# A change to a kernel

A Trainium2 kernel in raw Bass. Each change is traced through the code before it is run; then its result is given, and at the end why.

## The inputs

From the reference program:

~~~python
D_MODEL = 2048
BATCH = 1
SEQ = 512
DEPTH = 1
N_MIXERS = 4
N_SWA = (DEPTH + 3) // N_MIXERS
N_RWKV = (DEPTH + 2) // N_MIXERS
N_MLSTM = (DEPTH + 1) // N_MIXERS
N_FOX = DEPTH // N_MIXERS
SWA_HEAD_DIM = 64
SWA_HEADS = D_MODEL // SWA_HEAD_DIM
SWA_KV_HEADS = SWA_HEADS // 8
SWA_GROUP = SWA_HEADS // SWA_KV_HEADS
SWA_WIDTH = SWA_HEADS * SWA_HEAD_DIM
SWA_KV_WIDTH = SWA_KV_HEADS * SWA_HEAD_DIM
SWA_IN = 2 * SWA_WIDTH + 2 * SWA_KV_WIDTH
SWA_WINDOW = 128
SWA_BLOCK = 128
REL_BUCKETS = 32
REL_MAX_DIST = 128
RWKV_HEAD_DIM = 64
RWKV_HEADS = D_MODEL // RWKV_HEAD_DIM
RWKV_DECAY_LORA = 96
RWKV_AAA_LORA = 96
RWKV_N_MIX = 6
MLSTM_HEADS = 8
MLSTM_V_DIM = D_MODEL // MLSTM_HEADS
MLSTM_QK_DIM = MLSTM_V_DIM // 2
MLSTM_QK_WIDTH = MLSTM_HEADS * MLSTM_QK_DIM
MLSTM_V_WIDTH = MLSTM_HEADS * MLSTM_V_DIM
MLSTM_IN = 2 * MLSTM_QK_WIDTH + 3 * MLSTM_V_WIDTH + 2 * MLSTM_HEADS
MLSTM_CHUNK = 128
FOX_HEAD_DIM = 64
FOX_HEADS = D_MODEL // FOX_HEAD_DIM
FOX_BLOCK = 128
def setup_inputs(seed=0):
    out = dict(first_inputs(seed))
    for name, value in second_inputs(seed + 1).items():
        if name != "x":
            out[name + "_2"] = value
    return out
def setup_inputs(seed=0):
    import zlib
    import numpy as np
    out = dict(_drawn_inputs(seed))
    spreads = {}
    factors = {'swa_norm': 4.766,
     'swa_q_gain': 8.0,
     'swa_k_gain': 8.0,
     'swa_sinks': 8.0,
     'attn_norm_w_2': 4.489,
     'diff_subln_w_2': 7.967,
     'mla_q_norm_w_2': 8.0,
     'mla_kv_norm_w_2': 8.0,
     'final_norm_w_2': 2.865}
    for name, (base, spread) in spreads.items():
        noise = np.random.default_rng([zlib.crc32(name.encode()), seed]).standard_normal(out[name].shape)
        drawn = base * np.exp(spread * noise) if base else spread * noise
        out[name] = __import__('jax').numpy.asarray(drawn.astype(out[name].dtype))
    for name, factor in factors.items():
        out[name] = (out[name] * factor).astype(out[name].dtype)
    return out
~~~

## The kernel

This version passes the check below. Parts that the changes do not touch are left out, as marked.

~~~python
from contextlib import ExitStack
import math
import numpy as np
import concourse.bass as bass
from concourse import mybir
F32 = mybir.dt.float32
F32R = mybir.dt.float32r
ALU = mybir.AluOpType
ACT = mybir.ActivationFunctionType
AX = mybir.AxisListType
P = 128
D = 2048
S = 512
NT = S // P
KC = D // P
# ... lines 16 to 21 left out
GROUP = 8
# ... lines 23 to 27 left out
UNITS = (GROUP // 2) * NT
X_AT = [0, 128, 256, 512, 1024, 1536, 2048]
X_SUMS = [7, 9, 11, 13]
EARLY = 2
BANK_CUT = 272
META = 16
KEYS = S + META
# ... lines 35 to 41 left out
FULL = 96
# ... lines 43 to 46 left out
NU = 16
# ... lines 48 to 52 left out
NTH = {"out1": 0, "k": 1, "v": 2, "out2": 3}
PAIR_COL = {"out1": 512, "k": 1024, "v": 2048, "out2": 512}
SUM_AT = {"out1": 0, "x": 2, "out2": 6}
SUM_SLOT = {}
for slot, of in enumerate((("k", 0), ("out1", 0), ("k", 1), ("k", 2), ("out1", 1), ("out1", 2), ("out1", 3), ("k", 3),
                           *(("v", i) for i in range(4)), *(("out2", i) for i in range(4)))):
# ... lines 59 to 64 stand in the diff
    return (j + 1) * P + META
ALIBI_AT = [sum(width(i) for i in range(j)) for j in range(NT + 1)]
def alibi_distance():
    q = np.arange(P)[:, None]
    tiles = []
# ... lines 70 to 96 left out
def build(nc, a, out):
    with ExitStack() as ctx:
# ... lines 99 to 111 left out
        def sem(name):
            return ctx.enter_context(nc.semaphore(name))
        setA_hi, SETA = place("setA_hi", [P, KC, S], F32R)
        setA_lo = sb("setA_lo", [P, KC, S], F32R)
# ... lines 116 to 126 left out
        w_hi = sb("w_hi", [P, 4, CW], F32R)
        w_lo = sb("w_lo", [P, 4, CW], F32R)
# ... lines 129 to 132 left out
        ident = sb("ident", [P, P])
# ... lines 134 to 160 left out
        pT = sb("pT", [P, 2, 4, P])
# ... lines 162 to 196 left out
        pT2 = over("pT2", [P, 2, S], WORK)
        pTm = over("pTm", [P, 2, P], WORK + 4096)
# ... lines 199 to 259 left out
        acc = [ctx.enter_context(nc.psum_tensor(f"acc{t}", [P, CW], F32)) for t in range(NT)]
        sc2 = ctx.enter_context(nc.psum_tensor("sc2", [P, 2 * CW], F32))
        sc = [sc2[:, 0:CW], sc2[:, CW:2 * CW]]
        turn = [ctx.enter_context(nc.psum_tensor(f"turn{t}", [P, CW], F32)) for t in range(2)]
# ... lines 264 to 272 left out
        sum_d = {c: nc.dram_tensor(f"sum_{c}", (8, P, 4, CW), F32).ap() for c in NTH}
# ... lines 274 to 277 left out
        s_hi, s_lo, s_used = sem("s_hi"), sem("s_lo"), sem("s_used")
        s_acc, s_evac = sem("s_acc"), sem("s_evac")
        s_turned, s_turn_hi, s_turn_lo = sem("s_turned"), sem("s_turn_hi"), sem("s_turn_lo")
# ... lines 281 to 292 left out
        s_tr, s_pT, s_pv, s_o = sem("s_tr"), sem("s_pT"), sem("s_pv"), sem("s_o")
# ... lines 294 to 298 left out
        s_meta_in, s_mturn, s_metaF, s_metaH, s_metaT = (sem("s_" + n) for n in ("meta_in", "mturn", "metaF", "metaH", "metaT"))
        s_meta, s_mtmp, s_mevac, s_mstage, s_mst = (sem("s_" + n) for n in ("meta", "mtmp", "mevac", "mstage", "mst"))
# ... lines 301 to 303 left out
        s_lam, s_alibi, s_fin_w, s_x1in, s_h2, s_fin = (sem("s_" + n) for n in ("lam", "alibi", "fin_w", "x1in", "h2", "fin"))
# ... lines 305 to 311 left out
        s_block, s_sum2, s_sum3, s_sum4 = (sem(f"s_{n}") for n in ("block", "sum2", "sum3", "sum4"))
# ... lines 313 to 316 left out
        class Attend:
            def __init__(self, kind):
                self.mla = kind == "mla"
                self.comps = 1 if self.mla else 2
                self.batches = 3 if self.mla else 2
# ... lines 322 to 329 stand in the diff
        class Link:
            base, n = 0, 0
        link = Link()
        def after(eng, ins):
            link.n += 1
# ... lines 335 to 340 left out
        B, E, kind, number, raw_at, loads = {}, {}, [], [], [], []
        lows, raws, tiles = [0, 0], [0, 0], [0] * 8
        single = set()
        def load(which, n, singly=False):
            slot = len(loads) % 2
# ... lines 346 to 377 left out
        F_LAST = B[35]
        def free_slot(eng, g):
            if g >= 2:
                slot, which, n = loads[g - 2]
# ... lines 382 to 390 left out
        def wait_low(eng, f):
            if kind[f] == SPLIT:
                eng.wait_ge(s_lo, 8 + number[f] + 1)
            elif kind[f] == SUMMED:
                eng.wait_ge(s_wlo, number[f] + 1)
            else:
                eng.wait_ge(s_lastlo, number[f] + 1)
        def w_at(f):
            n = f - F_LAST
            if n < 0 or EARLY_WL <= n < EARLY_WL + 4:
                return w_hi[:, f % 4], w_lo[:, f % 4]
            if n < EARLY_WL:
                return wl_hi[:, n], wl_lo[:, n]
            return we_hi[:, n - 12], we_lo[:, n - 12]
        def raw_of(f):
            if kind[f] is None:
                return wl_raw[:, number[f]]
            slot, i, _ = raw_at[f]
            return w_raw[:, slot, i]
        last_bank = [acc[2], acc[3], turn[0], turn[1]]
# ... lines 411 to 413 left out
            if head == 0:
                return 6 + 2 * b if A.mla else 5 + 3 * b
            return 12 * head + ((2, 5, 7)[b] if A.mla else (2, 5)[b])
        def score_at(u):
            return CW - BANK_CUT if u % NT == NT - 1 else CW * (u % NT % 2)
        def key_blocks(n, low):
# ... lines 420 to 426 stand in the diff
            if m == 0:
                return stage_m0[:, 0:cols]
            return work[0:2 * META, :, 384:512] if m < 3 else stage_m[:, 0:cols]
        def meta_window(unit):
            return metaT[:, unit:unit + FULL // META].rearrange("p a b -> p (a b)")
# ... lines 432 to 436 left out
        def _(sp):
# ... lines 438 to 440 left out
            def small(dst, src):
                sp.dma_start(dst, src).then_inc(s_small, 16)
# ... lines 443 to 448 left out
            def load_chunk(w, col, quads=(0, 1, 2, 3)):
                for rows in quads:
                    slot = next_slot()
                    sp.dma_start(w_raw[:, slot], w[:, rows, :, col:col + CW]).then_inc(s_raw[slot], 16)
            def load_tile(f, src):
                slot, i, _ = raw_at[f]
                free_tile(sp, f)
                sp.dma_start(w_raw[:, slot, i], src).then_inc(s_tile[4 * slot + i], 16)
            def load_pair(c, w):
# ... lines 458 to 482 left out
                for m in range(8):
# ... lines 484 to 486 left out
                    if c == "out2" and m >= 4:
                        q = 2 * (m - 4)
                        sp.wait_ge(s_used, B[c] + FIRST + 4)
# ... lines 490 to 535 left out
            for j in range(1, 3):
                slot = next_slot()
                sp.dma_start(w_raw[:, slot], w_uq[:, :, j * CW:(j + 1) * CW]).then_inc(s_raw[slot], 16)
            for j in range(2):
                slot = next_slot()
                sp.dma_start(w_raw[:, slot, 0:2], w_ukv[:, :, 2 * j * CW:(2 * j + 1) * CW]).then_inc(s_raw[slot], 16)
                sp.dma_start(w_raw[:, slot, 2:4], w_ukv[:, :, (2 * j + 1) * CW:(2 * j + 2) * CW]).then_inc(s_raw_2nd[j], 16)
# ... lines 543 to 560 left out
        def _(pe):
            mm = nc.tensor.matmul
            def project(c, k, t, hi, lo, cols=CW, K=KC, kc=None):
# ... lines 564 to 571 left out
                elif k == 0 and c == 19:
                    if t < 2:
                        pe.wait_ge(s_comb, 8 * NTH["v"] + 7 + t)
                    elif t == 2:
                        pe.wait_ge(s_mevac, 4)
                elif k == 0:
                    pe.wait_ge(s_evac, 4 * E[c] + (t + 2) % 4 + 1 if c == 13 else 4 * E[c] + t + 1)
                rows = slice(t * P, (t + 1) * P)
                kc = k if kc is None else kc
                wh, wl = (w[:, 0:cols] for w in w_at(n))
                mm(acc[t][:, 0:cols], hi[:, kc, rows], wh, start=(k == 0), stop=False)
                mm(acc[t][:, 0:cols], hi[:, kc, rows], wl, start=False, stop=False)
                last = mm(acc[t][:, 0:cols], lo[:, kc, rows], wh, start=False, stop=(k == K - 1))
                if t == (1 if c == 12 else NT - 1):
                    last.then_inc(s_used, 1)
                elif k == K - 1:
# ... lines 588 to 597 stand in the diff
                pe.wait_ge(s_turn_lo, b + 1)
                for t, tile in enumerate(tiles):
                    last = nc.tensor.transpose(turn[bank][:, t * P:(t + 1) * P], tile, ident[:])
                last.then_inc(s_turned, 1)
                return last
            pe.sem_inc(s_used, 4)
            pe.sem_inc(s_tr, EARLY)
            pe.sem_inc(s_pv, EARLY)
            pe.sem_inc(MLA.pv, EARLY)
            pe.sem_inc(DIFF.pv, EARLY)
            pe.wait_ge(s_ident, 2)
            for n in range(WARM):
                mm(sc[1][:, 0:P], ident[:], ident[:], start=True, stop=True)
            for k in range(KC):
                for b in ([0, 1] if k == 0 else [k + 1] if k + 1 < KC else []):
# ... lines 613 to 618 stand in the diff
            pe.wait_ge(s_rel, 1)
            pe.wait_ge(s_small, 80)
            mm(sc[0][0:32, 0:BIAS_W], rel[:], marks[:], start=True, stop=True).then_inc(s_row_ps, 1)
            for k in range(KC):
                for t in range(NT):
                    project(1, k, t, setA_hi, setA_lo)
            def q_turn(g, b):
                if b == 0:
                    pe.wait_ge(s_kdup, g + 1)
                else:
                    pe.wait_ge(s_qn, g + 1)
                pe.wait_ge(s_qT, g * 5 + (b + 1))
                for t in range(NT):
                    tile = k_twice[:, t].rearrange("p a d -> p (a d)") if b == 0 else stage[:, t, (b - 1) * P:b * P]
                    last = nc.tensor.transpose(turn[(b + 1) % 2][:, t * P:(t + 1) * P], tile, ident[:])
                last.then_inc(s_qturn, 1)
            def scores(g, u):
# ... lines 636 to 638 left out
                pe.wait_ge(s_m, g * UNITS + u + EARLY)
# ... lines 640 to 645 left out
            def turn_p(g, u):
                j = u % NT
                pe.wait_ge(s_p, g * UNITS + u + 1)
                if u == 0:
                    pe.wait_ge(s_qT, g * 5 + (4 + 2))
                else:
                    pe.wait_ge(s_pT, g * UNITS + u)
# ... lines 653 to 657 left out
            def values(g, u):
                j = u % NT
                pe.wait_ge(s_pT, g * UNITS + u + 1)
                if u == 0:
                    pe.wait_ge(s_qT, g * 5 + (5 + 2))
                pe.wait_ge(s_o, g * UNITS + u + 1)
                for h in range(2):
                    for c in range(1 if j == 0 else 0, 2):
                        last = mm(o_ps[:, h * HD:(h + 1) * HD], pT[:, u % 2, 2 * h + c], vg[:, j - 1 + c],
                                  start=(c == (1 if j == 0 else 0)), stop=(c == 1))
                last.then_inc(s_pv, 1)
            for g in range(4):
                for H in range(32):
                    for t in (0, 1) if H % 2 == 0 else (2, 3):
                        project(g + 2, H // 2, t, setA_hi, setA_lo)
                    if 0 <= H - 16 < UNITS:
                        values(g, H - 16)
                    if 0 <= H - 14 < UNITS:
# ... lines 676 to 686 stand in the diff
                for k in range(KC):
                    for t in range(NT):
                        project(i + 6, k, t, setA_hi, setA_lo)
                    if 5 <= k < 9:
                        og_turn(i, k - 5)
            for k in range(KC):
                if 7 <= k < 11:
                    og_turn(3, k - 7)
                if k >= 12:
                    pe.wait_ge(s_turn_lo, 28 + (k - 12) + 1 + EARLY)
                elif k == 0:
                    pe.wait_ge(s_turn_lo, 28 + EARLY)
                for t in range(NT):
                    project(9, k, t, setB_hi, setB_lo)
            def product(c, p, i, hi, lo, dst, start, stop):
                wh, wl = w_at(B[c] + p)
# ... lines 703 to 705 left out
                if i == 1:
                    last.then_inc(s_used, 1)
                elif stop:
                    last.then_inc(s_prod, 1)
            def project_pair(c, straight):
                n, h1, h2 = NTH[c], H1[c], H2[c]
                pe.wait_ge(s_s, 2 * SUM_AT[c] + 4)
                for m in range(8):
                    for j in range(4):
                        p = 4 * m + j
                        wait_low(pe, B[c] + p)
                        for i in range(2):
# ... lines 718 to 722 left out
                            elif j == 2:
                                if m == 0:
                                    pe.wait_ge(s_evac, 4 * E[straight] + 4 + i + 1)
                                product(c, p, i, sx_hi[:, 0, m, top], sx_lo[:, 0, m, top], acc[i][:], m == 0, m == 7)
                            else:
                                if m == 0:
                                    pe.wait_ge(s_evac, 4 * E[straight] + 4 + 2 + i + 1)
# ... lines 730 to 747 left out
            def x1_turn(b, signal, count, src):
                if b % 4 == 0:
                    pe.wait_ge(signal, count)
# ... lines 751 to 794 left out
            def meta_product(c, p, unit, start, stop):
                wh, wl = w_at(B[c] + p)
# ... lines 797 to 886 left out
            pe.wait_ge(s_turn_lo, 54 + EARLY)
# ... lines 888 to 894 left out
            def head_turn(A, i, head, b):
# ... lines 896 to 899 left out
                if b == A.batches - 1:
                    if A.mla:
                        pe.wait_ge(A.o, i * NU + (count["pv"] + 1))
# ... lines 903 to 912 left out
                last.then_inc(A.full, 1)
            count = {"t0": 0, "pv": 0}
            def t0_use(A, i):
                pe.wait_ge(A.free, i * (4 * A.batches + NU) + (count["t0"] + 1))
                count["t0"] += 1
            def scores_mla(i, u):
                head, j = u // NT, u % NT
                buf = head % 2
                if j == 0:
                    pe.wait_ge(MLA.free, i * (4 * MLA.batches + NU) + (ready_at[head] + 1))
                pe.wait_ge(MLA.m, i * NU + u + (0 if j in (1, 2) else 1))
# ... lines 924 to 932 left out
                last.then_inc(MLA.score, 1)
            def scores_diff(i, u):
                head, j = u // NT, u % NT
                buf = head % 2
                if j == 0:
                    pe.wait_ge(DIFF.free, i * (4 * DIFF.batches + NU) + (ready_at[head] + 1))
                pe.wait_ge(DIFF.m, i * NU * 2 + u * 2 + 1)
# ... lines 940 to 942 left out
                if j == NT - 1:
                    if i == 0 and head == 0:
                        pe.wait_ge(s_km, 3)
                    pe.wait_ge(DIFF.free, i * (4 * DIFF.batches + NU) + (count["t0"] + 1))
                    near, far = key_blocks(4 * i + head, 0), key_blocks(4 * i + head, 1)
                    mm(far_ps, q_hi, near, start=True, stop=False)
                    mm(far_ps, q_lo, near, start=False, stop=False)
                    mm(far_ps, q_hi, far, start=False, stop=True).then_inc(s_far_ps, 1)
                for n, (a_, b_) in enumerate(((q_hi, k_hi), (q_lo, k_hi), (q_hi, k_lo))):
                    for comp in range(2):
                        rows = slice(comp * QKD, (comp + 1) * QKD)
                        last = mm(sc[comp][:, 0:keys.stop - keys.start], a_[rows], b_[rows], start=(n == 0), stop=(n == 2))
                        if n == 2:
                            last.then_inc(DIFF.score, 1)
            def turn_p2(A, i, u):
                j = u % NT
                pe.wait_ge(A.p if A.mla else A.w, i * NU + (u + 1))
                t0_use(A, i)
                pe.wait_ge(A.o, i * NU + (u + 1))
                if not A.mla and j == NT - 2:
                    pe.wait_ge(s_far, 2 * (4 * i + u // NT + 1))
                src = p2[:, u % 2, 0, KEYS - width(j):]
                nc.tensor.transpose(turn[1][0:META, P:2 * P], src[:, 0:META], ident[:])
                for b in range(j + 1):
                    last = nc.tensor.transpose(turn[0][:, b * P:(b + 1) * P], src[:, META + b * P:META + (b + 1) * P], ident[:])
                last.then_inc(A.full, 1)
            def values2(A, i, u):
                head, j = u // NT, u % NT
                buf = head % 2
                pe.wait_ge(A.free, i * (4 * A.batches + NU) + ((count["t0"] if A.mla else turned_at[u]) + 1))
                if j == 0:
                    pe.wait_ge(A.ld_v[buf], (i * 2 + (head // 2 + 1)) * 32)
# ... lines 975 to 980 stand in the diff
                count["t0"] = count["pv"] = 0
                ready_at.clear()
                for Q in range(4 * KC):
                    k, t = Q // 4, Q % 4
                    project(i + c0, k, t, setA_hi, setA_lo)
                    if A.mla and Q == 5:
                        pe.wait_ge(s_zero, 1)
                    for u in range(NU):
# ... lines 989 to 998 left out
                    for u in range(NU):
                        if Q == unit_time(u) + A.turn_after:
                            turn_p2(A, i, u)
                            turned_at[u] = count["t0"]
                    if not A.mla and Q == 5:
                        pe.wait_ge(s_km, 2)
            ready_at, turned_at = {}, {}
            for i in range(2):
                attend_body(MLA, i, 26)
            pe.wait_ge(MLA.o, 2 * NU + 1)
            pe.wait_ge(s_km_in, 16)
            for h in range(HEADS):
                last = nc.tensor.transpose(turn[1][:, h * META:(h + 1) * META], diff_km[:, h * VD:(h + 1) * VD],
                                           ident[0:META, 0:META])
# ... lines 1013 to 1021 stand in the diff
                for t in range(NT):
                    project(30, k, t, setA_hi, setA_lo)
                if 5 <= k < 9:
                    gate_turn(54, k - 5, 5)
                if 9 <= k < 13:
                    gate_turn(58, k - 9, 6, gate_0)
            for k in range(KC):
                for t in range(NT):
                    project(31, k, t, setA_hi, setA_lo)
                if 9 <= k < 13:
                    gate_turn(62, k - 9, 7)
            pe.wait_ge(s_turn_lo, 66 + EARLY)
            for k in range(KC):
                if 7 <= k < 11:
                    gate_turn(66, k - 7, 8)
                if k >= 12:
                    pe.wait_ge(s_turn_lo, 66 + (k - 12) + 1 + EARLY)
# ... lines 1039 to 1041 left out
            def project_last(n, t):
# ... lines 1043 to 1050 left out
                wh, wl = w_at(F_LAST + n)
# ... lines 1052 to 1063 left out
        def _(act):
            def make_hi(f):
# ... lines 1066 to 1068 left out
                else:
                    slot, i, target = raw_at[f]
                    if f in single:
                        act.wait_ge(s_tile[4 * slot + i], target)
                    elif i == 0:
                        act.wait_ge(s_raw[slot], target)
# ... lines 1075 to 1077 left out
                if f < F_LAST:
                    act.wait_ge(s_used, f + 1)
                elif f >= F_LAST + EARLY_WL:
                    act.wait_ge(s_used, f - EARLY_WL + 1 if f < F_LAST + 12 else F_LAST + 4)
                nc.scalar.activation(w_at(f)[0], raw_of(f), ACT.Copy).then_inc(done, 1)
            def split_hi(c, k):
                make_hi(B[c] + k + AHEAD)
            def evacuate(c, scale, end=None, cols=CW, dst=stage):
                end = B[c] + KC if end is None else end
                for n, t in enumerate((2, 3, 0, 1) if c == 12 else range(NT)):
                    if n < NT - 1:
                        act.wait_ge(s_acc, 3 * E[c] + n + 1)
                    else:
                        act.wait_ge(s_used, end + 4)
# ... lines 1092 to 1099 left out
            def store_meta(m, dst, col, part=None):
                act.wait_ge(s_mstage, m + 1)
                rows, src = dst[S:KEYS, col:col + CW], stage_of(m)
                if part is not None:
                    rows, src = rows.rearrange("m (t c) -> m t c", t=NT), src[part * META:(part + 1) * META]
                act.dma_start(rows, src).then_inc(s_mst, 16)
            def stored(chunk):
                act.wait_ge(s_short[chunk % 2], 16 * ((chunk - 18) // 2 + 1))
            def store(c, dst, col, m=None, src=stage, signal=s_st):
                cols = slice(col, col + CW)
                act.wait_ge(s_evac, 4 * E[c] + 8)
                act.dma_start(dst[0:S, :].rearrange("(t p) c -> p t c", p=P)[:, :, cols], src[:]).then_inc(signal, 16)
                if m is not None:
                    store_meta(m, dst, col)
            def turn_hi(b, bank, dst, gain):
                act.wait_ge(s_turned, b + 1)
                nc.scalar.activation(dst, turn[bank][:], ACT.Copy, scale=gain).then_inc(s_turn_hi, 1)
            act.dma_start(w_raw[:, 0, 0], a["swa_w_in"][0:P, 2048:2048 + CW]).then_inc(s_w0, 16)
            act.dma_start(gain_in[:], a["swa_norm"]).then_inc(s_gain_in, 16)
            act.sem_inc(s_evac, 4)
            act.sem_inc(MLA.free, 1)
            act.sem_inc(DIFF.free, 1)
# ... lines 1122 to 1124 left out
            nc.scalar.activation(w_hi[:, 0], w_raw[:, 0, 0], ACT.Copy).then_inc(s_hi, 1)
# ... lines 1126 to 1128 left out
            for f in range(1, AHEAD):
                nc.scalar.activation(w_hi[:, f], w_raw[:, 0, f], ACT.Copy).then_inc(s_hi, 1)
# ... lines 1131 to 1137 left out
            nc.scalar.activation(bias_row[:], sc[0][0:32, 0:BIAS_W], ACT.Copy).then_inc(s_row, 1)
# ... lines 1139 to 1144 left out
            def weigh(g, u):
                act.wait_ge(s_m, g * UNITS + u + 1 + EARLY)
                act.wait_ge(s_tr, g * UNITS + u + 1)
# ... lines 1148 to 1152 left out
            def keep_pT(g, u):
                act.wait_ge(s_tr, g * UNITS + u + 1 + EARLY)
                act.wait_ge(s_pv, g * UNITS + u + 1)
                nc.scalar.activation(pT[:, u % 2].rearrange("p a q -> p (a q)"), turn[0][:], ACT.Copy).then_inc(s_pT, 1)
            def keep_qT(g, b):
                act.wait_ge(s_qturn, g * 5 + b + 1)
                if b == 0:
                    nc.scalar.activation(kT_hi[:], turn[1][:], ACT.Copy).then_inc(s_qhi, 1)
                    return
                for h in range(2):
                    rows = slice(h * HD, (h + 1) * HD)
                    last = nc.scalar.activation(head_T(b, h)[rows], turn[(b + 1) % 2][rows], ACT.Copy)
                last.then_inc(s_qhi, 1)
            for g in range(4):
                for H in range(32):
                    if H == 1:
                        act.wait_ge(s_row_d, 16)
                        act.wait_ge(s_o, g * UNITS + 1)
                        flat, heads = row_d.rearrange("h q m -> h (q m)"), slice(g * GROUP, (g + 1) * GROUP)
                        for q in range(0, P, SKEW):
                            skew = flat[:, P - 1 - q:P - 1 - q + SKEW * (BIAS_W - 1)].rearrange("h (q m) -> q h m", q=SKEW)
# ... lines 1174 to 1181 stand in the diff
                        split_hi(2 + g, H // 2)
                    if H == 0:
                        act.wait_ge(s_evac, 4 * E[g + 1] + 8)
                        for t in range(NT):
                            nc.scalar.activation(work[:, t], stage[:, t], ACT.Square).then_inc(s_qsq, 1)
                        nc.scalar.activation(tables[:, 0, g:g + 1], ident[:, 0:1], ACT.Sqrt)
                    if H == 2:
                        act.wait_ge(s_qvar, g + 1)
                        nc.scalar.activation(r_q[:], ss_q[:], ACT.Sqrt).then_inc(s_qsqrt, 1)
                        nc.scalar.activation(tables[:, 1, g:g + 1], ident[:, 0:1], ACT.Exp)
                evacuate(g + 2, r_x)
            def gate_sigmoid(g):
                act.wait_ge(s_evac, 4 * E[g + 5] + 8)
# ... lines 1195 to 1209 left out
            def store_x1(c, n, src, tiles=slice(0, NT)):
                cols = slice(c * CW, (c + 1) * CW)
                act.wait_ge(s_x1, n)
                act.dma_start(x1_d.rearrange("(t p) c -> p t c", p=P)[:, tiles, cols], src[:, tiles]).then_inc(s_x1d, 16)
            def x1_hi(b, kc):
                turn_hi(b, b % 2, setA_hi[:, kc], gain_2[:, kc:kc + 1])
            def square_x1(c, t, src, junk):
                nc.scalar.activation(junk, src, ACT.Square, accum_out=ss_x1[:, t, c:c + 1]).then_inc(s_x1sq, 1)
            def split_s(c, b):
# ... lines 1219 to 1221 left out
                nc.scalar.activation(x_hi[:, :, pairs], sf[:, 0:2], ACT.Copy).then_inc(s_shi, 1)
                nc.scalar.activation(y_hi[:, :, pairs], sf[:, 2:4], ACT.Copy).then_inc(s_shi, 1)
            def begin_pair(c, straight, scale=None):
                for t in range(NT):
                    if t < NT - 1:
                        act.wait_ge(s_acc, 3 * E[straight] + t + 1)
                    else:
                        make_hi(B[c] + AHEAD)
                        act.wait_ge(s_used, B[c] + 4)
                    nc.scalar.activation(stage[:, t], acc[t][:], ACT.Copy,
                                         scale=scale[:, t:t + 1] if scale is not None else 1.0).then_inc(s_evac, 1)
            def keep_p1(c):
                bank, last = (banks_of[c][0], 21) if c in banks_of else (turn_pair, FIRST - 4)
                for i in range(2):
                    if i == 0:
                        act.wait_ge(s_prod, 7 * NTH[c] + 1)
                    else:
                        act.wait_ge(s_used, B[c] + last + 5)
                    nc.scalar.activation(parts_of[c][0][:, i], bank[i], ACT.Copy).then_inc(s_p1, 1)
            def scale_part(c, part, i):
                signal, n = ((s_comb, 8 * NTH[c] + 1 + i), (s_dif, 2 * NTH[c] + 1 + i),
                             (s_comb, 8 * NTH[c] + 7 + i), (s_comb, 8 * NTH[c] + 3 + i))[part]
                t, rows = i + (2 if part in (1, 3) else 0), parts_of[c][part][:, i]
                act.wait_ge(signal, n)
                nc.scalar.activation(rows, rows, ACT.Copy, scale=r_2[:, t:t + 1]).then_inc(s_scaled, 1)
            def store_half(n, src, col, signal):
                act.wait_ge(s_scaled, n)
                act.dma_start(kv_d[0:S, :].rearrange("(t p) c -> p t c", p=P)[:, :, col:col + CW], src[:]).then_inc(signal, 16)
# ... lines 1250 to 1306 left out
            for k in range(KC):
# ... lines 1308 to 1315 left out
                if k == 2:
                    act.wait_ge(s_used, B[13] + 4)
# ... lines 1318 to 1357 left out
            for p in range(AHEAD, PAIR + AHEAD):
# ... lines 1359 to 1370 left out
                if p in (54, 55, 57, 58):
                    f = (54, 55, 57, 58).index(p)
                    turn_hi(48 + f, f % 2, cqT_hi[:, f], gain_cq[:, f:f + 1])
            act.wait_ge(s_root, ROOT_CQ)
            stages = (stage, work)
            for c in range(3):
                for k in range(4):
                    split_hi(19 + c, k)
                    if k == 0 and c > 0:
# ... lines 1380 to 1386 stand in the diff
                            store_meta(2, kv_d, (2 + part) * CW, part)
                    if c == 1 and k == 1:
                        act.wait_ge(s_kpe_ps, 2)
                        for half in (slice(0, ROPE), slice(ROPE, P)):
                            nc.scalar.activation(kpeT_hi[half, META:KEYS], sc[1][0:ROPE, :], ACT.Copy)
                            last = nc.scalar.activation(kpeT_hi[half, 0:META], sc[0][0:ROPE, 0:META], ACT.Copy)
# ... lines 1393 to 1418 left out
            def keep_head(A, i, head, b):
                buf = head % 2
                act.wait_ge(A.full, i * (4 * A.batches + NU) + (count["t0"] + 1))
# ... lines 1422 to 1433 left out
                elif b < A.batches - 1:
                    nc.scalar.activation(qpT[ROPE:P, buf], turn[0][ROPE:P, :], ACT.Copy, scale=B_SCALE).then_inc(s_qp_hi, 1)
                    return
                else:
                    nc.scalar.activation(knT[:, buf, META:KEYS], turn[0][:], ACT.Copy)
                    last = nc.scalar.activation(knT[:, buf, 0:META], turn[1][:, 0:META], ACT.Copy)
                last.then_inc(A.free, 1)
            def weigh2(A, i, u, comp):
                lo, slot = S - (u % NT + 1) * P, u % 2 if A.mla else comp
                act.wait_ge(A.m, i * NU * A.comps + (u * A.comps + comp + 2))
                nc.scalar.activation(p2[:, u % 2, comp, lo:], sm2[:, slot, lo:], ACT.Exp, bias=negm_2[:, u % 2, comp:comp + 1], scale=-1.0,
                                     accum_out=den_2[:, u % 2, comp:comp + 1]).then_inc(A.p, 1)
            def keep_pT2(A, i, u):
                n = (u % NT + 1) * P
# ... lines 1448 to 1455 stand in the diff
                if j == 0 and n == 0:
                    act.wait_ge(s_alibi, 16)
                    act.wait_ge(s_small2, 9 * 16)
                if j == 0 and n < 2:
                    act.wait_ge(MLA.m, 2 * NU + 1)
                elif n >= 2:
                    act.wait_ge(DIFF.m, (n - 2) * NT * 2 + 2 * j + 3)
                nc.scalar.activation(alibi_h[:, head % 2, cols], alibi[:, cols], ACT.Copy, scale=slopes[:, n:n + 1]).then_inc(DIFF.slope, 1)
            def attend_body(A, i, c0, n_store, dst):
                count["t0"] = 0
# ... lines 1466 to 1491 left out
            nc.scalar.activation(km_hi[:], turn[1][:, 0:HEADS * META], ACT.Copy).then_inc(s_km, 1)
# ... lines 1493 to 1495 left out
            def gate_sigmoid2(src=stage):
                nc.scalar.activation(work[:], src[:], ACT.Sigmoid).then_inc(s_silu, 1)
            act.wait_ge(DIFF.pv, 2 * NU + EARLY)
            act.dma_start(gate_0[:], gate_d.rearrange("(t p) c -> p t c", p=P)).then_inc(s_gld, 16)
            for k in range(KC):
                split_hi(30, k)
                if k == 0:
                    act.wait_ge(s_evac, 4 * E[29] + 8)
# ... lines 1504 to 1513 left out
            for k in range(KC):
                split_hi(31, k)
                if k == 0:
                    act.wait_ge(s_evac, 4 * E[30] + 8)
# ... lines 1518 to 1583 left out
        def _(pool):
# ... lines 1585 to 1594 left out
            def block_sums(c, i, k):
                slot, rows, col, d = SUM_SLOT[c, i], slice(2 * i, 2 * i + 2), PAIR_COL[c], sum_d[c]
# ... lines 1597 to 1754 left out
        def _(dve):
# ... lines 1756 to 1799 left out
            def low_qT(g, b):
                dve.wait_ge(s_qhi, g * 5 + b + 1)
                if b == 0:
                    V.tensor_tensor(kT_lo[:], turn[1][:], kT_hi[:].bitcast(F32), ALU.subtract).then_inc(s_qT, 1)
                    return
                for h in range(2):
                    rows, rest = slice(h * HD, (h + 1) * HD), slice((1 - h) * HD, (2 - h) * HD)
                    last = V.tensor_tensor(head_T(b, h)[rest], turn[(b + 1) % 2][rows], head_T(b, h)[rows].bitcast(F32), ALU.subtract)
                last.then_inc(s_qT, 1)
            def soften(g, u):
                dve.wait_ge(s_score, g * UNITS + u + 1)
# ... lines 1811 to 1821 left out
            def denominators(g, u):
                dve.wait_ge(s_p, g * UNITS + u + 1)
                after(dve, V.tensor_tensor(den[:, u % 2], den[:, u % 2], sink_e[:, u % 2], ALU.add))
                after(dve, V.reciprocal(rden[:, u % 2], den[:, u % 2]))
            def keep_o(g, u):
                dve.wait_ge(s_pv, g * UNITS + u + 1 + EARLY)
                hp, j = u // NT, u % NT
                dst = o_nat[:, bass.ds(g, 1), j, hp * P:(hp + 1) * P].rearrange("p o (h d) -> p (o h) d", h=2)
                V.tensor_tensor(dst, o_ps[:, 0:P].rearrange("p (h d) -> p h d", h=2),
                                rden[:, u % 2].unsqueeze(2).to_broadcast([P, 2, HD]), ALU.mult).then_inc(s_o, 1)
            BODY = 1 + 1 + 4 + UNITS * 3
            start = link.n
            for g in range(4):
                link.base, link.n = g * BODY + start, 0
                for H in range(32):
# ... lines 1837 to 1848 left out
                    if H == 4:
# ... lines 1850 to 1857 left out
                        last.then_inc(s_qn, 1)
                        low_qT(g, 0)
                    if 0 <= H - 16 < UNITS:
                        keep_o(g, H - 16)
                    if 0 <= H - 14 < UNITS:
# ... lines 1863 to 1870 stand in the diff
            def gate(g, o_g, dst=stage):
                dve.wait_ge(s_silu, g + 1)
                after(dve, V.tensor_tensor(dst[:], dst[:], work[:], ALU.mult))
                V.tensor_tensor(dst[:], dst[:], o_g, ALU.mult).then_inc(s_og, 1)
            def gated_lo(b, kc):
                for f in range(4):
                    turn_lo(b + f, f % 2, setB_lo[:, kc + f], setB_hi[:, kc + f], 1.0)
            def gated_lo_sums(c, b, kc, first):
                sf = sums_of[c]
                dve.wait_ge(s_turn_lo, b + EARLY)
                after(dve, V.tensor_tensor(turned_b[:], setB_hi[:, first:first + 4].bitcast(F32),
                                           setB_lo[:, first:first + 4].bitcast(F32), ALU.add))
                for f in range(4):
                    dve.wait_ge(s_turn_hi, b + f + 1)
# ... lines 1885 to 1924 left out
            def product_done(c, n, i, p):
                if i == 0:
                    dve.wait_ge(s_prod, 7 * NTH[c] + n)
                else:
                    dve.wait_ge(s_used, B[c] + p + 5)
            def begin_second(c):
                n, (c_p, c_d, c_w, c_22) = 2 * NTH[c], parts_of[c]
                group_lo(c, FIRST)
                for i in range(2):
                    product_done(c, 2, i, FIRST - 3)
                    dve.wait_ge(s_p1, n + i + 1)
                    V.tensor_tensor(c_d[:, i], sc[i], c_p[:, i], ALU.subtract).then_inc(s_v, 1)
# ... lines 1937 to 2174 left out
            def soften2(A, i, u, comp):
                head, j = u // NT, u % NT
                lo, slot = S - (j + 1) * P, u % 2 if A.mla else comp
# ... lines 2178 to 2375 left out
~~~

## The check

Each version is built for the chip and then run in the instruction-level simulator with its race detector on. The run must end, and the outputs must be finite and agree with the reference within bounds. A version can fail by a data race, a semaphore race, a deadlock, NaN or inf, wrong values, a read of memory that it has not written, or a refusal by the build. The simulator fills memory that was never written with NaN and refuses most reads of bytes that still belong to an earlier tile.

## Change 1, to the kernel above

~~~diff
--- before.py
+++ after.py
@@ -59,6 +59,7 @@
     SUM_SLOT[of] = slot
 SIGNED_AT, META_UNITS = 4 * KC + 1, 104
 HALF = S // 2
+Q_TURNS = [[3, 8, 9, 10, 11]] + 3 * [[3, 7, 8, 9, 10]]
 EARLY_WL = 8
 X1_ORDER = [4, 5, 6, 7, 8, 9, 10, 11, 0, 1, 2, 3, 12, 13, 14, 15]
 def width(j):
@@ -322,8 +323,8 @@
                 self.turn_after, self.values_after = (3, 5) if self.mla else (4, 6)
                 self.ld_qk = [sem(f"s_{kind}_ld_qk{i}") for i in range(2)]
                 self.ld_v = [sem(f"s_{kind}_ld_v{i}") for i in range(2)]
-                self.full, self.free, self.score, self.m, self.p, self.pv, self.o = (
-                    sem(f"s_{kind}_{n}") for n in ("full", "free", "score", "m", "p", "pv", "o"))
+                self.full, self.free, self.score, self.m, self.p, self.pv, self.o, self.pTm = (
+                    sem(f"s_{kind}_{n}") for n in ("full", "free", "score", "m", "p", "pv", "o", "pTm"))
                 self.rope = sem("s_mla_rope") if self.mla else None
                 self.w, self.slope = (None, None) if self.mla else (sem("s_diff_w"), sem("s_diff_slope"))
         MLA, DIFF = Attend("mla"), Attend("diff")
@@ -420,7 +421,7 @@
             return km_in_q[:, n // 4, n % 4, VD + 2 * META * low:VD + 2 * META * (low + 1)]
         far_ps = turn[0][:, 0:2 * META]
         def meta_of(m):
-            return (2 * META, acc[2][:]) if m in (1, 2) else (META, sc[0])
+            return (2 * META, acc[2][:]) if m in (1, 2) else (META, sc[(m + 1) % 2] if m else sc[0])
         def sum_of(m):
             return (tmp_early if m < 2 else tmp_late)[0:meta_of(m)[0]]
         def stage_of(m, cols=CW):
@@ -588,10 +589,10 @@
                     last.then_inc(s_acc, 1)
             def project_meta(m, k, lhs, cols=CW, K=KC, slot=None):
                 if k == 0:
-                    pe.wait_ge(s_mevac, m + 1)
-                slot = k % 4 if slot is None else slot
-                mm(sc[0][0:FULL, 0:cols], lhs, w_hi[:, slot, 0:cols], start=(k == 0), stop=False)
-                last = mm(sc[0][0:FULL, 0:cols], lhs, w_lo[:, slot, 0:cols], start=False, stop=(k == K - 1))
+                    pe.wait_ge(s_mevac, max(m, 4) if m else 1)
+                slot, dst = k % 4 if slot is None else slot, meta_of(m)[1][0:FULL, 0:cols]
+                mm(dst, lhs, w_hi[:, slot, 0:cols], start=(k == 0), stop=False)
+                last = mm(dst, lhs, w_lo[:, slot, 0:cols], start=False, stop=(k == K - 1))
                 if k == K - 1:
                     last.then_inc(s_meta, 1)
             def turn4(b, bank, tiles):
@@ -613,6 +614,19 @@
                     if b * P in X_AT:
                         pe.wait_ge(s_x[X_AT.index(b * P)], 16)
                     turn4(b, b % 2, [x_nat[:, t, b * P:(b + 1) * P] for t in range(NT)])
+                if k == 0:
+                    pe.wait_ge(s_turn_hi, 1)
+                    wait_low(pe, 0)
+                    wh, wl = w_at(0)
+                    for t in range(NT):
+                        pe.wait_ge(s_evac, t + 1)
+                        mm(acc[t][:], setA_hi[:, 0, t * P:(t + 1) * P], wh, start=True, stop=False)
+                        mm(acc[t][:], setA_hi[:, 0, t * P:(t + 1) * P], wl, start=False, stop=False)
+                    pe.wait_ge(s_turn_lo, 1 + EARLY)
+                    for t in range(NT):
+                        last = mm(acc[t][:], setA_lo[:, 0, t * P:(t + 1) * P], wh, start=False, stop=False)
+                    last.then_inc(s_used, 1)
+                    continue
                 pe.wait_ge(s_turn_lo, k + 1 + EARLY)
                 for t in range(NT):
                     project(0, k, t, setA_hi, setA_lo)
@@ -676,11 +690,11 @@
                         turn_p(g, H - 14)
                     if 0 <= H - 12 < UNITS:
                         scores(g, H - 12)
-                    if H == 3 or 7 <= H < 11:
-                        q_turn(g, max(H - 6, 0))
-            pe.wait_ge(s_o, 4 * UNITS + 1)
+                    if H in Q_TURNS[g]:
+                        q_turn(g, Q_TURNS[g].index(H))
             def og_turn(g, f):
                 if f == 0:
+                    pe.wait_ge(s_o, 4 * UNITS + 1)
                     pe.wait_ge(s_og, g + 1)
                 last = turn4(g * 4 + (16 + f), f % 2, [stage[:, t, f * P:(f + 1) * P] for t in range(NT)])
             for i in range(3):
@@ -975,6 +989,7 @@
                 dst = turn[1][:, 2 * P:3 * P]
                 for b in range(j + 1):
                     mm(dst, pT2[:, u % 2, b * P:(b + 1) * P], nat_v[:, buf, b], start=(b == 0), stop=False)
+                pe.wait_ge(A.pTm, i * NU + u + 1)
                 mm(dst, pTm[:, u % 2], natm_v[:, buf], start=False, stop=True).then_inc(A.pv, 1)
                 count["pv"] += 1
             def attend_body(A, i, c0):
@@ -1013,9 +1028,9 @@
             last.then_inc(s_km_ps, 1)
             for i in range(2):
                 attend_body(DIFF, i, 28)
-            pe.wait_ge(DIFF.o, 2 * NU + 1)
             def gate_turn(b, f, og, src=stage):
                 if f == 0:
+                    pe.wait_ge(DIFF.o, 2 * NU + 1)
                     pe.wait_ge(s_og, og)
                 turn4(b + f, f % 2, [src[:, t, f * P:(f + 1) * P] for t in range(NT)])
             for k in range(KC):
@@ -1174,8 +1189,8 @@
                             act.dma_start(bias[q:q + SKEW], skew[:, heads, 0:256]).then_inc(s_bias, 16)
                     if 0 <= H - 13 < UNITS:
                         weigh(g, H - 13)
-                    if H == 3 or 7 <= H < 11:
-                        keep_qT(g, max(H - 6, 0))
+                    if H in Q_TURNS[g]:
+                        keep_qT(g, Q_TURNS[g].index(H))
                     if 0 <= H - 14 < UNITS:
                         keep_pT(g, H - 14)
                     if H % 2 == 0:
@@ -1380,7 +1395,9 @@
                         store(18 + c, qb_d, (c - 1) * CW, src=stages[(c - 1) % 2], signal=s_short[c % 2])
                     if c == 0 and 1 <= k < 3:
                         turn_hi(52 + k - 1, k - 1, ckvT_hi[:, k - 1], gain_ckv[:, k - 1:k])
-                    if c == 0:
+                    if (c, k) == (1, 0):
+                        scale_part("v", 1, 1)
+                    if c == 0 and k < 3:
                         scale_part("v", k // 2, k % 2)
                     if c == 1 and k == 0:
                         for part in range(2):
@@ -1448,8 +1465,8 @@
                 act.wait_ge(A.full, i * (4 * A.batches + NU) + (count["t0"] + 1))
                 count["t0"] += 1
                 act.wait_ge(A.pv, i * NU + (u + 1))
-                nc.scalar.activation(pT2[:, u % 2, 0:n], turn[0][:, 0:n], ACT.Copy)
-                nc.scalar.activation(pTm[0:META, u % 2], turn[1][0:META, P:2 * P], ACT.Copy).then_inc(A.free, 1)
+                nc.scalar.activation(pT2[:, u % 2, 0:n], turn[0][:, 0:n], ACT.Copy).then_inc(A.free, 1)
+                nc.scalar.activation(pTm[0:META, u % 2], turn[1][0:META, P:2 * P], ACT.Copy).then_inc(A.pTm, 1)
             count = {"t0": 0}
             def weigh_distances(i, head, j):
                 n, cols = 4 * i + head, slice(ALIBI_AT[j], ALIBI_AT[j + 1])
@@ -1863,8 +1880,8 @@
                         denominators(g, H - 14)
                     if 0 <= H - 12 < UNITS:
                         soften(g, H - 12)
-                    if 7 <= H < 11:
-                        low_qT(g, H - 6)
+                    if H in Q_TURNS[g][1:]:
+                        low_qT(g, Q_TURNS[g].index(H))
                 n_body = link.n
             assert n_body == BODY
             link.base, link.n = 0, start + 4 * BODY
~~~

### Trace

1. The diff, hunk by hunk.
- `Q_TURNS`: new table of the H steps for the five q turns. Group 0 moves from 7..10 to 8..11; groups 1 to 3 keep 3, 7..10.
- `Attend`: one new semaphore per kind, `pTm`.
- `meta_of`: m = 0 gives `sc[0]`, 1 and 2 give `acc[2]`, and m >= 3 alternates `sc[0]`, `sc[1]`.
- `project_meta`: takes its bank from `meta_of` and waits `s_mevac` at `max(m, 4)` instead of m+1 (1 for m = 0).
- First projection, k = 0: hi products run before the low half of x is ready; one `s_used` increment.
- The `s_o` wait moves into `og_turn`.
- `values2`: waits `A.pTm` only before the final matmul.
- The `DIFF.o` wait moves into `gate_turn`.
- `keep_qT` and `low_qT` follow `Q_TURNS`.
- `scale_part("v", 1, 1)` moves from (c, k) = (0, 3) to (1, 0).
- `keep_pT2`: `A.free` is signalled after the `pT2` copy, and the `pTm` copy signals `A.pTm`.

2. `Q_TURNS`, g = 0. PE issues turn 0 at H = 3, and turns 1..4 at H = 8..11. The ScalarE loop uses the same list. VectorE does index 0 in its H = 4 block and 1..4 from `Q_TURNS[g][1:]`. PE's first `scores` is at H = 12, after the turn at 11. Its first `turn_p` is at H = 14 and waits `s_qT` at 6. The count stays five per group, so 5g stays right. For g = 1, index(7) = 1 and index(10) = 4, as `H - 6` gave. Could ScalarE at H = 11 starve PE of weights? PE's H = 11 projection uses chunk 5, and `split_hi(2, 5)` at H = 10, which makes a tile `AHEAD` past 5, has already been issued. No cycle appears.

3. `project_meta`. `s_mevac` m+1 for m = 3 was 4, and is still 4. For m = 4 the wait is also 4, but the bank is `sc[1]` while m = 3 holds `sc[0]`. For m = 5 the wait is 5, which adds the evacuation of m = 3, the last meta user of `sc[0]`. For m = 6 the wait of 6 covers m = 4 in `sc[1]`. Each bank is free of the preceding meta result. The calls, the evacuation on VectorE and part of the neighbouring `kpe` use of `sc[1]` are left out, so nothing further can be claimed there. Rows 0:FULL and columns 0:cols fit a bank, and matmul into PSUM is legal.

4. First projection. `pe.wait_ge(s_turn_hi, 1)` covers ScalarE's write of hi chunk 0, whose increment sits on the activation. `wait_low(pe, 0)` covers the weights, since a low half is formed from its hi half. Banks: t = 0..3 wait `s_evac` at 1..4, and ScalarE gives `act.sem_inc(s_evac, 4)`. Each bank gets one `start=True`, then two accumulating products, the third after `s_turn_lo` reaches 1 + EARLY. Each bank has only one open group. The single `s_used` increment on t = 3 equals what `project` gives at k = 0. PE matmuls complete in program order, so it covers all twelve. `continue` skips only work already done. This closes.

5. `s_o` and `DIFF.o` moves. Between the old and new places PE runs chunk 6, or chunk 30, for k = 0..4 and the start of k = 5. Those projections write `acc[t]` alone, guarded by `s_evac`. The first writes to the `turn` banks come from f = 0 of `og_turn` or `gate_turn`, each now carrying the wait. Later f values follow on the same queue. Closed by the wait under `if f == 0`.

6. `scale_part("v", 1, 1)`. It waits `s_comb` at 8*2 + 7 + 1 = 24. PE's chunk 19 asks for `s_comb` 23 and 24 as well, not for `s_scaled`, so evacuating chunk 19 first makes no visible cycle. The four calls keep the order (0,0), (0,1), (1,0), (1,1). The last precedes the stores in `if c == 1 and k == 0`. Any unseen waiter on `s_scaled` is in the left-out part.

7. `pTm` handoff, buffer side. Does the last matmul of `values2` read a finished `pTm`? At i = 0, u = 0 it waits for 1, and ScalarE's first copy gives 1. At i = 1, u = 15 it waits for 32, the 32nd copy. The count matches. For reuse of `pTm[:, u % 2]`, `keep_pT2` waits `A.pv` at i*NU + u + 1 with a head start of 2, so unit u-2 is finished. Closed.

8. `pTm` handoff, PSUM source. The source is `turn[1][0:META, P:2 * P]`. May `turn_p2(u+1)` overwrite it early? It waits `A.o` at i*NU + u + 2. The final wait `MLA.o` at 2*NU + 1 implies a head start of one, so unit u's output was kept, which follows its final matmul and therefore its `pTm` copy. The bytes are safe from that writer.

9. What else touches that bank? `values2` has `dst = turn[1][:, 2 * P:3 * P]`. Each `turn` tensor is [P, CW] fp32, 512 columns, exactly one 2 KiB bank. The matmuls write all 128 partitions, including quadrant 0, where ScalarE reads partitions 0..15.
- Before: `values2` waited `A.free`, which the `pTm` copy incremented, so ScalarE had left the bank.
- After, DIFF i = 0, u = 0: ScalarE finishes the `pT2` copy and increments `A.free`. PE's wait at `turned_at[u] + 1` is met by exactly that increment. PE may issue `mm(dst, pT2..., nat_v...)` for b = 0 while ScalarE reads columns P:2P of the same bank. The `A.pTm` wait comes after the b loop.
- At j = 3, four matmuls precede the wait.

10. Could another wait order them? `A.ld_v` concerns DMA loads. `A.o` in `turn_p2(u)` concerns unit u-1. For MLA the wait is `count["t0"] + 1`. A head turn between the transpose and the values may add a later ScalarE signal, but nothing requires one for every unit. No printed line orders the `pTm` copy before the b loop.

11. Is it a fault when the columns differ? The Trainium skill's page "PSUM — Partial Sum Buffer" says a TensorE write and a ScalarE read in the same bank and quadrant collide even at disjoint columns, and advises guarding by bank and quadrant. The kernel follows this elsewhere: `turn_p2` waits `A.o` although the kept output lies in other columns of `turn[1]`. Projections between turn and values may hide the overlap in time, but they are not an order between engines.

12. Weighing. The unordered bank access of step 9 recurs in both attention bodies and is first met in MLA. The meta bank change is the other risk, with its surroundings unseen. The rest closes. The forecast is a race on the `turn[1]` bank between ScalarE's `pTm` copy and PE's value matmuls. The main doubt is whether the overlap is reported when timing keeps the two apart.

Verdict before the run: it fails with a data race (chance of passing: 30 in 100).

### Result

The version failed with a data race.

~~~text
PsumBankConflict: PSUM bank conflict (core 0): PE WRITE(turn1) and the earlier Activation READ(turn1) both use PSUM bank 7, partitions 0-31, and nothing orders them: the earlier instruction is Activation instruction #997 and engine PE is only synchronized with Activation instructions through #996.
Prior Instruction I-12714 : ACT Activation out=[dt.float32@pTm_133_set:[[256, 16], [1, 128]]] in=[dt.float32@turn1_set+128:[[512, 16], [1, 128]], 0, 1, 0] func=ActivationFunctionType.Copy  update:S[s_mla_pTm]++1
Current Instruction I-6994 :  PE Matmult wait:S[s_mla_ld_v0]>=32 out=[dt.float32@turn1_set+256:[[512, 128], [1, 128]]] in=[dt.float32@nat_v_119_set:[[1024, 128], [1, 128]], dt.float32@pT2_132_set:[[1024, 128], [1, 128]]] start_tensor_calc=True stop_tensor_calc=False tile_size=(128, 128) tile_position=(0, 0) 
~~~

## Trying a fix

Step 9 found it: Activation #997 is `keep_pT2`'s `pTm` copy reading `turn1` columns 128–255; `A.free` takes PE only through #996, the `pT2` copy, before writing column 256. `head_turn`'s last MLA batch likely has the same slip: its `A.o` wait omits a turned, not yet valued, unit.

~~~diff
--- before.py
+++ after.py
@@ -915,4 +915,6 @@
                     if A.mla:
                         pe.wait_ge(A.o, i * NU + (count["pv"] + 1))
+                        if count["pT"]:
+                            pe.wait_ge(A.pTm, i * NU + count["pT"])
                     for t in range(NT):
                         last = nc.tensor.transpose(turn[0][:, t * P:(t + 1) * P], nat_k[:, buf, t], ident[:])
@@ -988,11 +990,11 @@
                     pe.wait_ge(A.ld_v[buf], (i * 2 + (head // 2 + 1)) * 32)
                 dst = turn[1][:, 2 * P:3 * P]
+                pe.wait_ge(A.pTm, i * NU + u + 1)
                 for b in range(j + 1):
                     mm(dst, pT2[:, u % 2, b * P:(b + 1) * P], nat_v[:, buf, b], start=(b == 0), stop=False)
-                pe.wait_ge(A.pTm, i * NU + u + 1)
                 mm(dst, pTm[:, u % 2], natm_v[:, buf], start=False, stop=True).then_inc(A.pv, 1)
                 count["pv"] += 1
             def attend_body(A, i, c0):
-                count["t0"] = count["pv"] = 0
+                count["t0"] = count["pv"] = count["pT"] = 0
                 ready_at.clear()
                 for Q in range(4 * KC):
@@ -1016,4 +1018,5 @@
                             turn_p2(A, i, u)
                             turned_at[u] = count["t0"]
+                            count["pT"] = u + 1
                     if not A.mla and Q == 5:
                         pe.wait_ge(s_km, 2)
~~~

Both PE writers now wait for the `pTm` copy: `values2` at `i * NU + u + 1`, `head_turn` at the last unit turned. ScalarE makes that copy directly after the `pT2` copy, with no wait between, so no cycle appears. `A.free` still releases `turn[0]` early. The remaining risks are unseen users of `turn[1]` behind `A.free` and the meta bank change, whose VectorE evacuation and part of whose `kpe` neighbours are left out. Chance of passing: 74 in 100.

The patched version passed the check.

The run confirms that the printed lines now order both accesses; the patched version was not run on a chip. The early `values2` wait cures the fault but gives up overlapping the b loop with the `pTm` copy, while `turn[0]` is still freed early. The `head_turn` wait guesses at left-out lines, and no run tested it alone. "Both PE writers" is false: `turn_p2` writes `turn[1]` too, guarded by `A.o`.

## Why change 1 failed

PSUM is guarded by bank and quadrant: a TensorE write and a ScalarE read there collide even at disjoint columns, as the message and the Trainium skill's page "PSUM — Partial Sum Buffer" both have it. Before the change, the later copy's completion signalled `A.free`, so one wait covered both reads. A chip is exposed too when they overlap in time, with error 1004 and mostly wrong read data (not run).

The trace in hindsight. The forecast was right. Steps 9 and 10 decided it. Step 6 is false in "It waits `s_comb` at 8*2 + 7 + 1 = 24": part 1 takes the second tuple entry, `s_dif` at 2*2 + 1 + 1 = 6; 24 belongs to part 2. Step 5 is false in "the start of k = 5": `og_turn` and `gate_turn` follow all four projections of k = 5. Neither touches the finding. Steps 3 and 6 leaned on left-out lines, as they said; the patched version keeps both hunks and passes. The result settles step 12's doubt: the checker objects to the missing order, first in MLA.

To carry over. When one completion signal is split so that a consumer can start earlier, list every PSUM bank and quadrant that the later instruction of the pair still reads or writes. Check that nothing another engine may now start earlier touches one of them, whatever the columns, unless another wait orders it.
